# Gated convolution mixer block followed by a top-4 mixture of experts

A Trainium2 kernel in Tile, and a series of changes to it. Each change is traced through the code, then its result is given.

The first phase computes modulation vectors, a gated mixer with two causal convolutions and matmuls on split high and low operands, layer norms and the router, which selects 4 of 32 experts for each of 256 tokens. The second phase walks 32 expert positions: experts 0 and 1 come first, and the other 30 follow an order that `rank` writes into `oc` from the token counts. At each position SyncE loads 12 weight tiles, TensorE gathers tokens by a 0/1 matrix and runs `up` and `down` in units of 32 tokens, and VectorE and ScalarE apply `swiglu`, the gates and the sums into `acc`. Seventeen weight tiles form a ring whose members are handed out again, and, past the first 17, a load is skipped when its expert has no tokens. Tile's dependencies order the engines, and `tc.If` on the counts skips the unused units.

## The inputs

The reference program's inputs, by name, type and shape:

~~~text
x: float32 [1, 256, 1024]
c: float32 [1, 1024]
ada_w: float32 [1, 1024, 6144]
ada_b: float32 [1, 6144]
w_in: float32 [1, 1024, 7168]
b_in: float32 [1, 7168]
conv_a_w: float32 [1, 31, 1024]
conv_a_b: float32 [1, 1024]
ln_a_g: float32 [1, 1024]
ln_a_b: float32 [1, 1024]
conv_b_w: float32 [1, 3, 1024]
w_pa: float32 [1, 1024, 1024]
b_pa: float32 [1, 1024]
w_pb: float32 [1, 1024, 1024]
w_o: float32 [1, 1024, 1024]
ln1_g: float32 [1, 1024]
ln1_b: float32 [1, 1024]
router_w: float32 [1, 1024, 32]
router_b: float32 [1, 32]
w1: float32 [1, 32, 1024, 2048]
b1: float32 [1, 32, 2048]
w2: float32 [1, 32, 1024, 1024]
b2: float32 [1, 32, 1024]
ln2_g: float32 [1, 1024]
ln2_b: float32 [1, 1024]
~~~

## The kernel

This version passes the check below. Parts that the changes do not touch are left out, as marked.

~~~python
import numpy as np
from contextlib import ExitStack
import concourse.bass as bass
import concourse.tile as tile
from concourse import mybir
from concourse.masks import make_identity
from concourse._compat import with_exitstack
F32 = mybir.dt.float32
F32R = mybir.dt.float32r
BF16 = mybir.dt.bfloat16
I32 = mybir.dt.int32
AF = mybir.ActivationFunctionType
ALU = mybir.AluOpType
AX = mybir.AxisListType
PSUM = bass.MemoryType.PSUM
ENG = mybir.EngineType
D = 1024
SEQ = 256
KT = D // 128
NT = SEQ // 128
NE = 32
CONV_A = 31
CONV_B = 3
PADA, PADB = CONV_A - 1, CONV_B - 1
SLOT = 32
NUNIT = SEQ // SLOT
KSTEP = 4
MAIN = 5
ALPHA = 2.0 ** 0.25
EPS = 1e-5
LIMIT = 7.0
SW_ALPHA = 1.702
BIG = 3.0e38
WBUFS = 12
XBUFS = 5
_PK = [("b_in", 56), ("conv_a_w", 8 * CONV_A), ("conv_a_b", 8), ("ln_a_g", 8),
       ("ln_a_b", 8), ("conv_b_w", 8 * CONV_B), ("b_pa", 8), ("router_w", 8 * NE)]
OFF = {}
# ... lines 39 to 41 left out
    _o += _w
NPK = _o
FIXED = 2
_N = NE - FIXED
_RANKS = [_N - 1, _N - 2, _N - 3]
for _i in range(_N // 3 - 1):
    _RANKS += [_i, _N - 3 - _N // 3 - _i, _N - 4 - _i]
def _plan():
    e = np.arange(NE, dtype=np.float32)
    free = e >= FIXED
    mul, add = np.where(free, NE, 0), np.where(free, NE - 1 - e, -1)
    rank_at = np.concatenate([np.full(FIXED, -1), _RANKS])
    fixed = np.diag(np.where(free, 0, 1))
    rows = [np.broadcast_to(v, (NE, NE)) for v in (mul, add, rank_at)] + [fixed]
    return np.concatenate(rows + [v[:, None] for v in (mul, add, e)], axis=1).astype(np.float32)
A_VAL, A_GATE, GB, GC, HB, Z_GA, Z_GB = range(7)
CONV_STEP = {A_VAL: 5, A_GATE: 5, GC: 4, HB: 2, GB: 5, Z_GB: 6, None: 6, Z_GA: 6}
def _view(tile_, shape, off=0, dtype=F32):
    n = int(np.prod(shape))
    a = tile_[:, off:off + (n // 2 if dtype == BF16 else n)]
    if dtype != F32:
        a = a.bitcast(dtype)
    if len(shape) == 1:
        return a
    return a.rearrange("p (a b) -> p a b", a=shape[0])
class Banks:
    def __init__(self, banks):
        self.banks, self.n = banks, 0
    def tile(self, shape, dtype, name=None, tag=None):
        self.n += 1
        a = self.banks[self.n % len(self.banks)][0:shape[0], 0:int(np.prod(shape[1:]))]
        if len(shape) == 2:
            return a
        names = "abc"[:len(shape) - 1]
        return a.rearrange(f"p ({' '.join(names)}) -> p {' '.join(names)}",
                           **{c: shape[k + 1] for k, c in enumerate(names)})
@with_exitstack
def mixer_moe_kernel(ctx, tc, x, cond, packed, ada_w, w_in, w_pa, w_pb, w_o, ln1, ln2, router_b, w1, b1, w2, b2, plan, out):
    nc = tc.nc
    ctx.enter_context(tc.manual_schedule())
    wpool = ctx.enter_context(tc.tile_pool(name="wpool", bufs=WBUFS))
    keep = ctx.enter_context(tc.tile_pool(name="keep", bufs=1))
    state = {"pools": [wpool] * WBUFS, "n": 0, "ring": None}
    def wtile():
        pools, n = state["pools"], state["n"]
        state["n"] += 1
        ring = state["ring"]
        if ring is not None and n >= len(pools):
            return ring[n % len(pools)]
        t = pools[n % len(pools)].tile([128, 2048], F32, name="wchunk")
        if ring is not None:
            ring.append(t)
        return t
    def wload(src):
        w = wtile()
        if len(src.shape) == 3:
            nc.sync.dma_start(w.rearrange("p (k f) -> p k f", k=src.shape[1]), src)
        else:
            nc.sync.dma_start(w, src)
        return w
    pc_ = keep.tile([128, 56], F32, name="pc_")
    nc.sync.dma_start(pc_, cond)
    c_in, ada_b = pc_[:, 0:8], pc_[:, 8:56]
    b1c = keep.tile([128, NE * 16], F32, name="b1c")
    identf = keep.tile([128, 128], F32, name="identf")
    make_identity(nc, identf)
    identb = keep.tile([128, 128], BF16, name="identb")
    nc.vector.tensor_copy(identb, identf)
    slot_id = keep.tile([128, 2, 4, SLOT], F32, name="slot_id")
    nc.gpsimd.iota(slot_id, pattern=[[SLOT, 2], [0, 4], [1, SLOT]], base=1, channel_multiplier=0,
                   allow_small_or_imprecise_dtypes=True)
    tri = keep.tile([128, 128], BF16, name="tri")
    onesb = keep.tile([128, 128], BF16, name="onesb")
    nc.vector.memset(onesb, 1.0)
    epsc = keep.tile([128, 1], F32, name="epsc")
    nc.vector.memset(epsc, EPS)
    modT = keep.tile([128, 48], F32, name="modT")
    rb = keep.tile([128, NE], F32, name="rb")
    csr = keep.tile([128, KT, 32], F32, name="csr")
    posm = keep.tile([128, NT, NE], F32, name="posm")
    gates = keep.tile([128, NT, NE], F32, name="gates")
    gpart = keep.tile([128, NT, NE, 3], BF16, name="gpart")
    counts = keep.tile([128, NE], I32, name="counts")
    lg = keep.tile([128, NT, NE + 4], F32, name="lg")
    nc.gpsimd.memset(lg, BIG)
    plan_ = keep.tile([NE, 4 * NE + 3], F32, name="plan_")
    cf = keep.tile([NE, NE], F32, name="cf")
    cc = keep.tile([NE, 1], F32, name="cc")
    oc = keep.tile([128, 2, NE], I32, name="oc")
    pos_c = [keep.tile([128, NT], F32, name=f"pos{i}") for i in range(2)]
    gate_c = [keep.tile([128, NT, 3], BF16, name=f"gate{i}") for i in range(2)]
    b1_c = [keep.tile([128, 16], F32, name=f"b1_{i}") for i in range(2)]
    m8s = [keep.tile([128, 8], F32, name=f"m8_{t}") for t in range(NT)]
    sel = keep.tile([128, NT, NE], BF16, name="sel")
    slot = [keep.tile([128, n], F32, name=f"slot{i}") for i, n in
# ... lines 137 to 143 left out
    X = _view(slot[1], (NT, D))
# ... lines 145 to 150 left out
    def ln_stats(pool, pieces, tag):
        st = pool.tile([128, len(pieces), 6], F32, name=f"st{tag}")
        for i, p in enumerate(pieces):
            nc.vector.bn_stats(st[:, i, :], p)
        return ln_finish(pool, st, tag)
    def ln_finish(pool, st, tag):
        mv = pool.tile([128, 2], F32, name=f"mv{tag}")
        nc.vector.bn_aggr(mv, st)
        rstd = pool.tile([128, 1], F32, name=f"rstd{tag}")
        nc.scalar.activation(rstd, mv[:, 1:2], AF.Sqrt, bias=epsc)
        nc.vector.reciprocal(rstd, rstd)
        return mv[:, 0:1], rstd
    def halves(a):
        return [a[:, 0:512], a[:, 512:1024]]
    def split(hi, lo, src, eng):
        nc.scalar.copy(hi, src)
        eng.tensor_tensor(lo, src, hi.bitcast(F32), op=ALU.subtract)
    def ada_mm(pp, v, ch):
        pm = pp.tile([128, 128], F32, name="pm", tag="c")
        for kh in range(2):
            w = wload(ada_w[4 * v + 2 * ch + kh])
            for k in range(4):
                for g in range(4):
                    nc.tensor.matmul(pm[32 * g:32 * g + 32, :], csr[:, 4 * kh + k, :],
                                     w[:, k * 512 + g * 128: k * 512 + g * 128 + 128],
                                     start=(kh == 0 and k == 0), stop=(kh == 1 and k == 3), skip_group_check=True)
        return pm
    def ada_out(pp, sm, v, ch, pm, bias=0.0):
        ms = sm.tile([128, 2, 128], F32, name="ms", tag="sg")
        nc.scalar.copy(ms[:, 0, :], pm)
        pt = pp.tile([128, 4, 32], F32, name="pt", tag="c")
        nc.tensor.transpose(pt.rearrange("p g r -> p (g r)"), ms[:, 0, :], identf)
        i = 8 * v + 4 * ch
        nc.vector.scalar_tensor_tensor(modT[:, i:i + 4], pt[:, :, 0], bias, ada_b[:, i:i + 4], op0=ALU.add, op1=ALU.add)
    def ada2_mm(pp, v):
        pm = pp.tile([128, 2, 128], F32, name="pm2", tag="c")
# ... lines 187 to 194 left out
    def ada2_out(pp, sm, v, pm, bias=0.0):
        ms = sm.tile([128, 2, 128], F32, name="ms", tag="sg")
        nc.scalar.copy(ms, pm)
        pt = pp.tile([128, 2, 4, 32], F32, name="pt2", tag="c")
        for c in range(2):
            nc.tensor.transpose(pt[:, c].rearrange("p g r -> p (g r)"), ms[:, c, :], identf)
        i = 8 * v
        nc.vector.scalar_tensor_tensor(modT[:, i:i + 8].rearrange("p (g c) -> p c g", c=2), pt[:, :, :, 0], bias,
                                       ada_b[:, i:i + 8].rearrange("p (g c) -> p c g", c=2), op0=ALU.add, op1=ALU.add)
    def bcast_vec(pp, v, dst):
        for h in range(2):
            pb = pp.tile([128, 4, 128], F32, name="pb", tag="c")
            for k in range(4):
                c = 8 * v + 4 * h + k
                nc.tensor.matmul(pb[:, k, :], modT[:, c:c + 1].to_broadcast([128, 128]), identf, start=True, stop=True)
            nc.scalar.copy(dst[:, h * 512:(h + 1) * 512], pb.rearrange("p k c -> p (k c)"))
    xstack = ctx.enter_context(ExitStack())
    with ExitStack() as p1:
        sm = p1.enter_context(tc.tile_pool(name="sm", bufs=2))
        pk = sm.tile([128, NPK], F32, name="pk", bufs=1)
        def par(name, i=0, n=1):
            return pk[:, OFF[name] + i: OFF[name] + i + n]
        wstack = ExitStack()
        fr = wstack.enter_context(tc.tile_pool(name="fr", bufs=1))
        pcs = wstack.enter_context(tc.tile_pool(name="pcs", bufs=2))
        fry_stack = ExitStack()
        fry = fry_stack.enter_context(tc.tile_pool(name="fry", bufs=1))
        psz = p1.enter_context(tc.tile_pool(name="psz", bufs=4, space=PSUM))
        psm = p1.enter_context(tc.tile_pool(name="psm", bufs=4, space=PSUM))
        cs = sm.tile([128, KT], F32, name="cs", bufs=1)
# ... lines 225 to 227 left out
        rowi = sm.tile([128, 128], F32, name="rowi", tag="t1", bufs=4)
# ... lines 229 to 234 left out
        for t in range(NT):
            for h in range(2):
                tp = psz.tile([128, 4, 128], F32, name="tpx", tag="z")
# ... lines 238 to 240 left out
        uh = fr.tile([128, KT, SEQ], F32R, name="uh")
        ul = fr.tile([128, KT, SEQ], F32R, name="ul")
        yh = fry.tile([128, KT, SEQ], F32R, name="yh")
        yl = fry.tile([128, KT, SEQ], F32R, name="yl")
# ... lines 245 to 259 left out
        def conv_taps(b):
            def first(b):
                nc.vector.tensor_scalar(cv[:, b, :], ya[:, b, 0:SEQ], par("conv_a_w", b * CONV_A),
                                        par("conv_a_b", b), op0=ALU.mult, op1=ALU.add)
            def tap(b, k):
                nc.vector.scalar_tensor_tensor(cv[:, b, :], ya[:, b, k:k + SEQ], par("conv_a_w", b * CONV_A + k),
                                               cv[:, b, :], op0=ALU.mult, op1=ALU.add)
            for bb in (b - 1, b):
                conv.append(lambda bb=bb: first(bb))
            for k in range(1, CONV_A):
                for bb in (b - 1, b):
                    conv.append(lambda bb=bb, k=k: tap(bb, k))
        def drain(n):
            for _ in range(min(n, len(conv))):
                conv.pop(0)()
        def ev_gate(dst):
            def f(b, ps, bias):
                nc.scalar.activation(dst[:, b % 2, :], ps, AF.Sigmoid, bias=bias)
            return f
        def ev_copy(dst):
            def f(b, ps, bias):
                nc.scalar.activation(dst[:, b % 2, :], ps, AF.Identity, bias=bias)
            return f
        def ev_aval(gate):
            def f(b, ps, bias):
                nc.vector.scalar_tensor_tensor(ya[:, b, PADA:], ps, bias, gate[:, b % 2, :], op0=ALU.add, op1=ALU.mult)
                if b % 2:
                    conv_taps(b)
            return f
        def ev_hb(gcs):
            def f(b, ps, bias):
                p = sm.tile([128, PADB + SEQ], F32, name="pp")
                nc.gpsimd.memset(p[:, 0:PADB], 0.0)
                nc.vector.scalar_tensor_tensor(p[:, PADB:], ps, bias, gcs[:, b % 2, :], op0=ALU.add, op1=ALU.mult)
                nc.vector.tensor_scalar(yb[:, b, :], p[:, 0:SEQ], par("conv_b_w", b * CONV_B), None, op0=ALU.mult)
                for k in range(1, CONV_B):
                    nc.vector.scalar_tensor_tensor(yb[:, b, :], p[:, k:k + SEQ], par("conv_b_w", b * CONV_B + k),
                                                   yb[:, b, :], op0=ALU.mult, op1=ALU.add)
            return f
        def ev_gb(b, ps, bias):
            nc.vector.scalar_tensor_tensor(yb[:, b, :], ps, bias, yb[:, b, :], op0=ALU.add, op1=ALU.mult)
            split(yh[:, b, :], yl[:, b, :], yb[:, b, :], nc.vector)
        def ev_pb(sig):
            def f(b, ps, bias):
                nc.vector.tensor_tensor(mT[:, b, :], ps, sig[:, b % 2, :], op=ALU.mult)
            return f
        def ev_zga(b, ps, bias):
            nc.scalar.activation(sga[:, b, :], ps, AF.Sigmoid, bias=bias)
        def ev_pa(b, ps, bias):
            t_ = sm.tile([128, SEQ], F32, name="pat", tag="t1", bufs=4)
            nc.vector.scalar_tensor_tensor(t_, ps, par("b_pa", b), sga[:, b, :], op0=ALU.add, op1=ALU.mult)
            nc.vector.tensor_tensor(mT[:, b, :], mT[:, b, :], t_, op=ALU.add)
            split(uh[:, b, :], ul[:, b, :], mT[:, b, :], nc.vector)
        sga = _view(slot[1], (KT, SEQ))
        def split_w(w, j, n):
            hi = pcs.tile([128, KT, 128], F32R, name="whi")
            lo = pcs.tile([128, KT, 128], F32R, name="wlo")
            split(hi, lo, w.rearrange("p (k c) -> p k c", k=KT)[:, :, j * 128:(j + 1) * 128],
                  nc.vector if n % 4 == 3 else nc.gpsimd)
            return hi, lo
        items = []
        def section(sec, c, ev):
            for j in range(2):
                items.append(("blk", w_in[4 * sec + c], j, 2 * c + j, (uh, ul), ev, sec))
        def section_y(src, c, ev):
            for j in range(2):
                items.append(("blk", src[c], j, 2 * c + j, (yh, yl), ev, None))
        def hook(f):
            items.append(("hook", f))
        def aux():
            return sm.tile([128, 2, SEQ], F32, name="aux")
        cell = {}
        def lazy(ev, key):
            return lambda b, ps, bias: ev(cell[key])(b, ps, bias)
# ... lines 334 to 350 left out
        def ln_mean():
            drain(10000)
            onesd = sm.tile([128, 128], F32, name="onesd", bufs=1)
            nc.gpsimd.memset(onesd, 1.0 / D)
            pmu = psm.tile([128, SEQ], F32, name="pmu", tag="c")
            for b in range(KT):
                nc.tensor.matmul(pmu, onesd, cv[:, b, :], start=(b == 0), stop=(b == KT - 1))
            cell["onesd"], cell["pmu"] = onesd, pmu
        def ln_center(b0, b1):
            for b in range(b0, b1):
                nc.vector.tensor_tensor(cv[:, b, :], cv[:, b, :], cell["pmu"], op=ALU.subtract)
                sq = sm.tile([128, SEQ], F32, name="sq", tag="t1", bufs=4)
                nc.scalar.activation(sq, cv[:, b, :], AF.Square)
                cell["sq", b] = sq
        def ln_var(b0, b1):
            if b0 == 0:
                cell["pvar"] = psm.tile([128, SEQ], F32, name="pvar", tag="c")
            for b in range(b0, b1):
                nc.tensor.matmul(cell["pvar"], cell["onesd"], cell["sq", b], start=(b == 0), stop=(b == KT - 1))
        def ln_rstd():
            rs = sm.tile([128, SEQ], F32, name="rs", tag="rr", bufs=3)
            v = sm.tile([128, SEQ], F32, name="rv", tag="rr", bufs=3)
            t_ = sm.tile([128, SEQ], F32, name="rt", tag="rr", bufs=3)
# ... lines 374 to 381 left out
        def ln_norm(b0, b1):
            for b in range(b0, b1):
                nc.vector.tensor_tensor(cv[:, b, :], cv[:, b, :], cell["rs"], op=ALU.mult)
            for b in range(b0, b1):
                nc.vector.tensor_scalar(cv[:, b, :], cv[:, b, :], par("ln_a_g", b), par("ln_a_b", b),
                                        op0=ALU.mult, op1=ALU.add)
        def ln_silu(b0, b1):
            for b in range(b0, b1):
                sg = sm.tile([128, SEQ], F32, name="sgm", tag="t1", bufs=4)
                nc.scalar.activation(sg, cv[:, b, :], AF.Sigmoid)
                nc.vector.tensor_tensor(cv[:, b, :], cv[:, b, :], sg, op=ALU.mult)
                cell["sg", b] = sg
        def ln_split(b0, b1):
            for b in range(b0, b1):
                split(yh[:, b, :], yl[:, b, :], cv[:, b, :], nc.vector if b % 2 else nc.gpsimd)
# ... lines 397 to 420 left out
        LOOK = 2
        ready = {}
        loaded = {}
        def prepare(n):
            if n >= len(blks):
                return
            _, src, j, b, ops, ev, sec = blks[n]
            if j == 0:
                loaded["w"] = wload(src)
            ready[n] = split_w(loaded["w"], j, n)
# ... lines 431 to 433 left out
        for it in items:
# ... lines 435 to 439 left out
            ps = psz.tile([128, SEQ], F32, name="zps", tag="z")
# ... lines 441 to 450 left out
        wop = wstack.enter_context(tc.tile_pool(name="wop", bufs=2))
        g1b = _view(slot[3], (D,))
        lnw = _view(slot[2], (2, D))
        mvr = [sm.tile([128, 2], F32, name=f"mvr{t}", bufs=1) for t in range(NT)]
        rsr = [sm.tile([128, 1], F32, name=f"rsr{t}", bufs=1) for t in range(NT)]
        stats = [sm.tile([128, 4, 6], F32, name=f"str{t}", bufs=1) for t in range(NT)]
        wo = {}
        def prep_wo(n):
# ... lines 459 to 464 left out
            hi = pool.tile([128, 4, 256], F32R, name="whi")
            lo = pool.tile([128, 4, 256], F32R, name="wlo")
# ... lines 467 to 478 left out
        for c in range(4):
            ps = [psz.tile([128, SEQ], F32, name=f"yps{t}", tag="z") for t in range(NT)]
# ... lines 481 to 491 left out
            gy = [sm.tile([128, 256], F32, name="gy", tag="t1", bufs=4) for t in range(NT)]
# ... lines 493 to 508 left out
        xpool = xstack.enter_context(tc.tile_pool(name="xpool", bufs=XBUFS, side="right", reuse_waits="tile"))
        late = p1.enter_context(tc.tile_pool(name="late", bufs=1, reuse_waits="tile"))
        u2T = late.tile([128, KT, SEQ], F32, name="u2T")
        st2 = [sm.tile([128, 2, 6], F32, name=f"stu{t}", bufs=1) for t in range(NT)]
        mv2 = [sm.tile([128, 2], F32, name=f"mvu{t}", bufs=1) for t in range(NT)]
        rs2 = [sm.tile([128, 1], F32, name=f"rsu{t}", bufs=1) for t in range(NT)]
        nb2 = [sm.tile([128, 1], F32, name=f"nbu{t}", bufs=1) for t in range(NT)]
        nbr = sm.tile([128, 1], F32, name="nbr", bufs=1)
        tpn = {}
        HS = [slice(0, 512), slice(512, 1024)]
        def stats_u(t):
            for h in range(2):
                nc.vector.bn_stats(st2[t][:, h, :], X[:, t, HS[h]])
            nc.vector.bn_aggr(mv2[t], st2[t])
        def scale_u(t):
            nc.vector.reciprocal(rs2[t], rs2[t])
            nc.vector.scalar_tensor_tensor(nb2[t], mv2[t][:, 0:1], -1.0, rs2[t], op0=ALU.mult, op1=ALU.mult)
        def u2_a(t):
            for h in range(2):
# ... lines 528 to 531 left out
                tp = psz.tile([128, 4, 128], F32, name="tpn", tag="z")
# ... lines 533 to 545 left out
        def x1_a(h):
            nc.vector.scalar_tensor_tensor(X[:, 0, HS[h]], X[:, 0, HS[h]], mvr[0][:, 0:1], lnw[:, 0, HS[h]],
                                           op0=ALU.subtract, op1=ALU.mult)
# ... lines 549 to 574 left out
        pl = psm.tile([128, SEQ], F32, name="pl", tag="c")
# ... lines 576 to 579 left out
        def sub(eng, out_, a_, b_):
            eng.tensor_tensor(out_, a_, b_, op=ALU.subtract)
        sub(nc.gpsimd, n1[:, 0, :], n1[:, 0, :], npart[0][:, 0, :])
        nc.vector.tensor_copy(npart[0][:, 1, :], n1[:, 1, :])
        ls = sm.tile([128, SEQ], F32, name="ls", bufs=1)
# ... lines 585 to 590 left out
        NP = NE + 4
        for t in range(NT):
            plt = psm.tile([128, 4, NE], F32, name="plt", tag="c")
            nc.tensor.transpose(plt.rearrange("p g e -> p (g e)"), ls[:, t * 128:(t + 1) * 128], identf)
            l4 = sm.tile([128, NE], F32, name="l4")
            nc.vector.tensor_reduce(l4, plt.rearrange("p g e -> p e g"), axis=AX.X, op=ALU.add)
            nc.vector.tensor_tensor(lg[:, t, 0:NE], l4, rb, op=ALU.add)
        for t in range(NT):
            nc.vector.max(m8s[t], lg[:, t, :])
        rps = []
        for t in range(NT):
            rp = sm.tile([128, NP], F32, name="rp")
            nc.vector.match_replace(rp, m8s[t], lg[:, t, :], -BIG)
            rps.append(rp)
        for t in range(NT):
            nc.vector.tensor_tensor(sel[:, t, :], rps[t][:, 0:NE], lg[:, t, 0:NE], op=ALU.not_equal)
        pc = psm.tile([128, NT + 1, NE], F32, name="pc", tag="c")
        nc.tensor.matmul(pc[:, 0, :], tri, sel[:, 0, :], start=True, stop=True)
        nc.tensor.matmul(pc[:, 1, :], onesb, sel[:, 0, :], start=True, stop=False)
        nc.tensor.matmul(pc[:, 1, :], tri, sel[:, 1, :], start=False, stop=True)
        nc.tensor.matmul(pc[:, 2, :], onesb, sel[:, 0, :], start=True, stop=False)
        nc.tensor.matmul(pc[:, 2, :], onesb, sel[:, 1, :], start=False, stop=True)
        sub(nc.vector, npart[2][:, 1, 0:512], n1[:, 1, 0:512], npart[1][:, 1, 0:512])
        nc.vector.tensor_tensor(posm, pc[:, 0:NT, :], sel, op=ALU.mult)
        nc.vector.tensor_copy(counts, pc[:, NT, :])
        nc.scalar.copy(cf, pc[0:NE, NT, :])
        pcc = psm.tile([NE, 1], F32, name="pcc", tag="c")
        for t in range(NT):
            nc.tensor.matmul(pcc, sel[:, t, :], onesb[:, 0:1], start=(t == 0), stop=(t == NT - 1))
        nc.scalar.copy(cc, pcc)
    def softmax(sm):
        dl = sm.tile([128, NT, NE], F32, name="dl", bufs=1)
        for t in range(NT):
            nc.vector.tensor_scalar(dl[:, t, :], lg[:, t, 0:NE], m8s[t][:, 4:5], 0.0, op0=ALU.subtract, op1=ALU.min)
        sg = sm.tile([128, NT, NE], F32, name="esg", bufs=1)
        nc.scalar.activation(sg, dl, AF.Sigmoid)
        nc.vector.tensor_scalar(dl, sg, -1.0, 1.0, op0=ALU.mult, op1=ALU.add)
        nc.vector.tensor_tensor(sg, sg, sel, op=ALU.mult)
        nc.vector.reciprocal(dl, dl)
        nc.vector.tensor_tensor(sg, sg, dl, op=ALU.mult)
        ssum = sm.tile([128, NT], F32, name="ssum", bufs=1)
        nc.vector.tensor_reduce(ssum, sg, axis=AX.X, op=ALU.add)
        nc.vector.reciprocal(ssum, ssum)
        nc.vector.tensor_tensor(gates, sg, ssum[:, :, None].to_broadcast([128, NT, NE]), op=ALU.mult)
        gr = sm.tile([128, NT, NE], F32, name="gr", bufs=1)
        nc.scalar.copy(gpart[:, :, :, 0], gates)
        nc.vector.tensor_tensor(gr, gates, gpart[:, :, :, 0], op=ALU.subtract)
        nc.scalar.copy(gpart[:, :, :, 1], gr)
        nc.vector.tensor_tensor(gpart[:, :, :, 2], gr, gpart[:, :, :, 1], op=ALU.subtract)
    with ExitStack() as p2:
        one = p2.enter_context(tc.tile_pool(name="one", bufs=1, reuse_waits="tile"))
        sm = p2.enter_context(tc.tile_pool(name="sm2", bufs=1, reuse_waits="tile"))
        psb = p2.enter_context(tc.tile_pool(name="psb", bufs=1, space=PSUM))
        state["pools"] = [wpool] * WBUFS + [xpool] * XBUFS
        state["n"] = 0
        state["ring"] = []
        ph = [psb.tile([128, 512], F32, name=f"ph{i}") for i in range(4)]
        py = [psb.tile([128, 512], F32, name=f"py{i}") for i in range(2)]
        px = psb.tile([128, 512], F32, name="px")
        pcm = psb.tile([128, 512], F32, name="pcm")
        ph.append(py[1])
        pcb = [py[0], py[1], px, pcm]
        spare = Banks([px, pcm])
        wide = (2, 2, 2, 2, 1, 1)
        dds = [one.tile([128, NT, n, 4 * SLOT], BF16, name=f"dd{i}") for i, n in enumerate(wide)]
        xts = [one.tile([128, KT, n, SLOT], F32, name=f"xt{i}") for i, n in enumerate((2, 2, 2, 1))]
        acts = [one.tile([128, 4, 2, SLOT], F32, name=f"act{i}") for i in range(MAIN)]
        ys = [one.tile([128, D], F32, name=f"ys{i}") for i in range(2)]
        cms = [one.tile([128, NT * 128], F32, name=f"cm{i}") for i in range(2)]
        nc.gpsimd.memset(ys[1], 0.0)
        yt = [one.tile([128, 256], F32, name=f"yt{i}") for i in range(2)]
        cm_extra = acts[2].rearrange("p a b c -> p (a b c)")
        g2g = one.tile([128, 256], F32, name="g2g")
        def place(e, u):
            i, at = (e % 2, e % 2) if u < 2 else (u // 2 * 2 + e % 2, 1 + u // 2)
            return dds[i][:, :, u % 2], xts[at][:, :, u % 2]
        def gather(e, i, at, u, n):
            for t in range(NT):
                dst = dds[i][:, t, 0:n].rearrange("p u (g s) -> p u g s", g=4)
                if u == 0:
                    nc.vector.tensor_scalar(dst, slot_id[:, 0:n], pos_c[e % 2][:, t:t + 1], None, op0=ALU.is_equal)
                else:
                    nc.vector.tensor_scalar(dst, slot_id[:, 0:n], float(u * SLOT), pos_c[e % 2][:, t:t + 1],
                                            op0=ALU.add, op1=ALU.is_equal)
            yield
            pv = px[:, 0:KT * n * SLOT].rearrange("p (k u s) -> p k u s", k=KT, u=n)
            for kt in range(KT):
                for t in range(NT):
                    for c in range(3):
                        nc.tensor.matmul(pv[:, kt], npart[c][:, t, kt * 128:(kt + 1) * 128],
                                         dds[i][:, t, 0:n, 0:SLOT], start=(t == 0 and c == 0), stop=(t == 1 and c == 2))
            for op, v in ((ALU.mult, modT[:, 32:40]), (ALU.add, modT[:, 24:32])):
                xt = xts[at][:, :, 0:n]
                nc.vector.tensor_tensor(xt, pv if op is ALU.mult else xt,
                                        v[:, :, None, None].to_broadcast([128, KT, n, SLOT]), op=op)
            yield
        def up(e, u, w, kt, i, xt=None):
            if xt is None:
                xt = place(e, u)[1]
            for g in range(4):
                nc.tensor.matmul(ph[i][32 * g:32 * g + 32, :], xt[:, kt], w[kt][:, g * 512:(g + 1) * 512],
                                 start=(kt == 0), stop=(kt == KT - 1), skip_group_check=True)
        def turn(i, at):
            hs = xts[at].rearrange("p k u s -> p (k u s)")
            nc.scalar.copy(hs, ph[i])
            pt = ph[i].rearrange("p (f g s) -> p f g s", f=4, g=4)
            for f in range(4):
                nc.tensor.transpose(pt[:, f].rearrange("p g s -> p (g s)"), hs[:, f * 128:(f + 1) * 128], identf)
        def swiglu(e, i, to=None):
            pt = ph[i].rearrange("p (f g s) -> p f g s", f=4, g=4)
            hb = sm.tile([128, 4, 4, SLOT], F32, name="hb")
            glu, lin = hb[:, :, 0:2, :], hb[:, :, 2:4, :]
            b1v = b1_c[e % 2].rearrange("p (f g) -> p f g", f=4)[:, :, :, None].to_broadcast([128, 4, 4, SLOT])
            nc.vector.tensor_tensor(hb, pt, b1v, op=ALU.add)
            nc.vector.tensor_scalar(glu, glu, LIMIT, None, op0=ALU.min)
            sg = sm.tile([128, 4, 2, SLOT], F32, name="sg")
            nc.scalar.activation(sg, glu, AF.Sigmoid, scale=SW_ALPHA)
            nc.vector.tensor_scalar(lin, lin, LIMIT, -LIMIT, op0=ALU.min, op1=ALU.max)
            nc.vector.scalar_tensor_tensor(lin, lin, 1.0, glu, op0=ALU.add, op1=ALU.mult)
            nc.vector.tensor_tensor(acts[i if to is None else to], lin, sg, op=ALU.mult)
        def down(e, dd, w, i, to, cm, block=None, gain=None, then=None):
            act, y, out_, m = acts[i], py[i % 2], yt[i % 2], 128
            r = slice(0, 128)
            if block is not None:
                m, r = 32, slice(32 * block, 32 * block + 32)
            for t in range(NT):
                nc.tensor.matmul(pcm[r, t * 128:(t + 1) * 128], dd[:, t, 0:m], identb, start=True, stop=True)
            for t in range(NT):
                nc.tensor.matmul(pcm[:, NT * 128:NT * 128 + 3], dd[:, t], gate_c[e % 2][:, t, :],
                                 start=(t == 0), stop=(t == NT - 1))
            gs = sm.tile([128, 1], F32, name="gs")
            nc.vector.tensor_reduce(gs, pcm[:, NT * 128:NT * 128 + 3], axis=AX.X, op=ALU.add)
            nc.scalar.copy(cm[r, :], pcm[r, 0:NT * 128])
            for kt in range(KT):
                for g in range(4):
                    o = (kt % 2) * 1024 + g * 256
                    nc.tensor.matmul(y[32 * g:32 * g + 32, 0:256], act[:, kt % 4, kt // 4, :],
                                     w[8 + kt // 2][:, o:o + 256], start=(kt == 0), stop=(kt == KT - 1),
                                     skip_group_check=True)
            if then:
                then()
            if gain is None:
                nc.scalar.activation(out_, y[:, 0:256], AF.Copy, scale=gs)
            else:
                nc.vector.scalar_tensor_tensor(out_, y[:, 0:256], gs, gain, op0=ALU.mult, op1=ALU.mult)
            if block is not None:
                for g in range(4):
                    nc.vector.tensor_copy(to[r, g * 256:(g + 1) * 256], out_[32 * g:32 * g + 32, :])
        def unit_down(e, u, w, gain=None, then=None):
            if u == 1:
                nc.vector.memset(cms[1], 0.0)
            down(e, place(e, u)[0], w, u, ys[u > 0], cms[u > 0], (u - 1) if u else e % 4, gain, then)
        def combine(i, dst):
            for t in range(NT):
                for h in range(2):
                    nc.tensor.matmul(pcb[2 * t + h], cms[i][:, t * 128:(t + 1) * 128], ys[i][:, h * 512:h * 512 + 512],
                                     start=True, stop=True)
                    if dst is not None:
                        a = dst[:, t, h * 512:h * 512 + 512]
                        nc.vector.tensor_tensor(a, a, pcb[2 * t + h], op=ALU.add)
        def extra(e, w, n, u=MAIN):
            if u == NUNIT:
                return
            with tc.If(n > u * SLOT):
                i = 3 - e % 2
                for _ in gather(e, i, 2, u, 1):
                    pass
                for kt in range(KT):
                    up(e, u, w, kt, 3, xts[2][:, :, 0])
                turn(3, 2)
                swiglu(e, 3, 0)
                down(e, dds[i][:, :, 0], w, 0, None, cm_extra)
                for t in range(NT):
                    for g in range(4):
                        r = slice(32 * g, 32 * g + 32)
                        nc.tensor.matmul(pcb[g][:, 0:256], cm_extra[r, t * 128:(t + 1) * 128], yt[0][r, :],
                                         start=True, stop=True)
                    for g in range(4):
                        a = acc[:, t, g * 256:(g + 1) * 256]
                        nc.vector.tensor_tensor(a, a, pcb[g][:, 0:256], op=ALU.add)
                extra(e, w, n, u + 1)
                if u == MAIN:
                    for _ in gather(e, 2 + e % 2, 2, 2, 2):
                        pass
        def nested(n, f, u=1):
            if u < MAIN:
                with tc.If(n > u * SLOT):
                    f(u)
                    nested(n, f, u + 1)
        def bias_term(b2c):
            gatesT = sm.tile([NE, NT, 128], F32, name="gatesT", tag="sg")
            for t in range(NT):
                pg = spare.tile([NE, 128], F32)
                nc.tensor.transpose(pg, gates[:, t, :], identf)
                nc.vector.tensor_copy(gatesT[:, t, :], pg)
            for half in range(2):
                hs_ = slice(half * 512, half * 512 + 512)
                for t in range(NT):
                    pa = spare.tile([128, 512], F32)
                    nc.tensor.matmul(pa, gatesT[:, t, :], b2c[:, hs_], start=True, stop=True)
                    nc.vector.tensor_tensor(acc[:, t, hs_], acc[:, t, hs_], pa, op=ALU.add)
        def value(a, top, engines):
            return nc.values_load(a, engines=engines, min_val=0, max_val=top,
                                  skip_runtime_bounds_check_because="an expert, or how many tokens it has")
        def counts_of(e):
            a = counts[0:1, e:e + 1] if e < FIXED else oc[0:1, 1, e:e + 1]
            if e >= FIXED:
                which[e] = value(oc[0:1, 0, e:e + 1], NE - 1, (ENG.DVE,))
            return value(a, SEQ, (ENG.PE, ENG.Activation, ENG.DVE)), value(a, SEQ, (ENG.PE,))
        def fetch_positions(e):
            i = e if e < FIXED else which[e]
            nc.vector.tensor_copy(pos_c[e % 2], posm[:, :, bass.ds(i, 1)].rearrange("p t a -> p (t a)"))
        def fetch(e):
            i = e if e < FIXED else which[e]
            nc.vector.tensor_copy(gate_c[e % 2], gpart[:, :, bass.ds(i, 1), :].rearrange("p t a c -> p (t a) c"))
            nc.vector.tensor_copy(b1_c[e % 2], b1c[:, bass.ds(i * 16, 16)])
        def weights(e):
            if e < FIXED:
                i, n = e, None
            else:
                i, n = (value(oc[0:1, v, e:e + 1], (NE - 1, SEQ)[v], (ENG.SP,)) for v in range(2))
            w = []
            for k in range(12):
                if k < KT:
                    src = w1[bass.ds(i, 1), k * 128:(k + 1) * 128, :].rearrange("a p f -> p a f")
                else:
                    src = w2[bass.ds(i, 1), (k - KT) * 256:(k - KT + 1) * 256, :].rearrange("a (k p) f -> p (a k) f", p=128)
                t = wtile()
                always = 12 * e + k < WBUFS + XBUFS
                if e < FIXED and not always and n is None:
                    n = value(counts[0:1, e:e + 1], SEQ, (ENG.SP,))
                nc.sync.dma_start(t.rearrange("p (k f) -> p k f", k=src.shape[1]), src, cond=None if always else n > 0)
                w.append(t)
            return w
        def rank():
            mul, add, at, fixed = (plan_[:, i * NE:(i + 1) * NE] for i in range(4))
            kr = sm.tile([NE, NE], F32, name="kr")
            kc = sm.tile([NE, 1], F32, name="kc")
            rk = sm.tile([NE, 1], F32, name="rk")
            nc.vector.tensor_tensor(kr, cf, mul, op=ALU.mult)
            nc.vector.tensor_scalar(kc, cc, plan_[:, 4 * NE:4 * NE + 1], plan_[:, 4 * NE + 1:4 * NE + 2],
                                    op0=ALU.mult, op1=ALU.add)
            nc.vector.tensor_tensor(kr, kr, add, op=ALU.add)
            nc.vector.tensor_scalar(kr, kr, kc, None, op0=ALU.is_gt)
            nc.vector.tensor_reduce(rk, kr, axis=AX.X, op=ALU.add)
            nc.vector.scalar_tensor_tensor(kr, at, rk, fixed, op0=ALU.is_equal, op1=ALU.add)
            def finish():
                po = ph[2][:, 0:2 * NE].rearrange("p (a e) -> p a e", a=2)
                for i, v in enumerate((plan_[:, 4 * NE + 2:4 * NE + 3], cc)):
                    nc.tensor.matmul(po[:, i, :], v.to_broadcast([NE, 128]), kr, start=True, stop=True)
                nc.vector.tensor_copy(oc, po)
            return finish
        def more_places(e):
            with tc.If(ns[e][0] > 2 * SLOT):
                for _ in gather(e, 2 + e % 2, 2, 2, 2):
                    pass
                with tc.If(ns[e][0] > 4 * SLOT):
                    for _ in gather(e, 4 + e % 2, 3, 4, 1):
                        pass
# ... lines 850 to 852 left out
        next(start)
        nc.vector.tensor_tensor(npart[2][:, 1, 512:], n1[:, 1, 512:], npart[1][:, 1, 512:], op=ALU.subtract)
        next(start)
        nc.gpsimd.memset(acc, 0.0)
        ns = {0: counts_of(0)}
        more_places(0)
        ns[1] = counts_of(1)
        for e in range(NE):
            last = e == NE - 1
            n, npe = ns[e]
            w = weights(e)
            if e == 2:
                b2w = wtile()
                nc.sync.dma_start(b2w[0:NE, 0:D], b2)
            if not last:
                fetch_positions(e + 1)
                following = gather(e + 1, (e + 1) % 2, (e + 1) % 2, 0, 2)
                next(following)
            if e == 0:
                ordered = rank()
                softmax(sm)
                fetch(0)
            extra(e, w, n)
            if last:
                bcast_vec(spare, 5, g2b)
                for g in range(4):
                    r = slice(32 * g, 32 * g + 32)
                    nc.vector.tensor_copy(g2g[r, :], g2b[r, g * 256:(g + 1) * 256])
                nc.vector.tensor_tensor(ys[0][0:96, :], ys[0][0:96, :], g2b[0:96, :], op=ALU.mult)
                for i, dst in enumerate((ln2g, ln2b)):
                    nc.sync.dma_start(dst, ln2[i:i + 1, :].to_broadcast([128, D]))
            for kt in range(KT):
                up(e, 0, w, kt, 0)
                if e == 0 and kt == 3:
                    ordered()
                if e and kt == 1:
                    if e % 4 == 0:
                        combine(0, acc)
                    with tc.If(ns[e - 1][0] > SLOT):
                        combine(1, acc)
                if kt % KSTEP == KSTEP - 1:
                    def more(u):
                        for k in range(kt - KSTEP + 1, kt + 1):
                            up(e, u, w, k, u)
                    nested(npe, more)
                if kt == 5 and e + 2 < NE:
                    ns[e + 2] = counts_of(e + 2)
            turn(0, e % 2)
            nested(n, lambda u: turn(u, 2 if u % 2 else e % 2))
            swiglu(e, 0)
            if not last:
                next(following)
                more_places(e + 1)
                with tc.If(n > SLOT):
                    swiglu(e, 1)
                    with tc.If(n > 4 * SLOT):
                        swiglu(e, 4)
                unit_down(e, 0, w)
                def unit(u):
                    if u + 1 < 4:
                        with tc.If(n > (u + 1) * SLOT):
                            swiglu(e, u + 1)
                    unit_down(e, u, w)
                nested(n, unit)
                fetch(e + 1)
            else:
                def unit(u):
                    if u < 4:
                        swiglu(e, u)
                    unit_down(e, u, w)
                with tc.If(n > SLOT):
                    with tc.If(n > 4 * SLOT):
                        swiglu(e, 4)
                    nested(n, unit)
                    combine(1, acc)
                def fold():
                    for t in range(NT):
                        nc.vector.tensor_tensor(acc[:, t, :], acc[:, t, :], g2b, op=ALU.mult)
                    for t in range(NT):
                        nc.vector.scalar_tensor_tensor(X[:, t, :], X[:, t, :], ALPHA, acc[:, t, :],
                                                       op0=ALU.mult, op1=ALU.add)
# ... lines 934 to 936 left out
        so = [one.tile([128, 2, 6], F32, name=f"so{t}") for t in range(NT)]
        mo = [one.tile([128, 2], F32, name=f"mo{t}") for t in range(NT)]
        ro = [one.tile([128, 1], F32, name=f"ro{t}") for t in range(NT)]
        nbo = one.tile([128, 1], F32, name="nbo")
        HS = [slice(0, 512), slice(512, 1024)]
# ... lines 942 to 969 left out
def _chunks(w, cols):
    n = w.shape[1] // cols
    return np.ascontiguousarray(w.reshape(KT, 128, n, cols).transpose(2, 1, 0, 3)).reshape(n, 128, KT * cols)
def _cols(v):
    return v.reshape(-1, 128).T
def kernel(**inputs):
# ... lines 976 to 1013 left out
    for name, v in arrays.items():
        v = np.ascontiguousarray(v)
        feed[f"in_{name}_dram"] = v
        args.append(nc.dram_tensor(f"in_{name}_dram", v.shape, mybir.dt.from_np(v.dtype), kind="ExternalInput").ap())
    o = nc.dram_tensor("out_0_dram", (1, SEQ, D), F32, kind="ExternalOutput").ap()
# ... lines 1019 to 1023 left out
~~~

## The check

Each version is built for the chip and then run in the instruction-level simulator with its race detector on. The run must end, and the outputs must be finite and agree with the reference within bounds. A version can fail by a data race (a PSUM bank conflict among them), a semaphore race, a deadlock, NaN or inf, wrong values, a read of memory that it has not written, or a refusal by the build. The simulator fills memory that was never written with NaN and refuses most reads of bytes that still belong to an earlier tile. Tile gives a tile its slot at its first write; tiles of one tag take their slots in the order in which the code first writes them, while other ready work may be reordered; a deadlock over slots is found when the kernel is built.

## Change 1, to the kernel above

~~~diff
--- before.py
+++ after.py
@@ -42,10 +42,9 @@
     _o += _w
 NPK = _o
 FIXED = 2
-_N = NE - FIXED
-_RANKS = [_N - 1, _N - 2, _N - 3]
-for _i in range(_N // 3 - 1):
-    _RANKS += [_i, _N - 3 - _N // 3 - _i, _N - 4 - _i]
+_RANKS = [NE - FIXED - 1, NE - FIXED - 2]
+for _i in range((NE - FIXED - 2) // 2):
+    _RANKS += [_i, NE - FIXED - 3 - _i]
 def _plan():
     e = np.arange(NE, dtype=np.float32)
     free = e >= FIXED
@@ -619,19 +618,19 @@
             nc.tensor.matmul(pcc, sel[:, t, :], onesb[:, 0:1], start=(t == 0), stop=(t == NT - 1))
         nc.scalar.copy(cc, pcc)
     def softmax(sm):
-        dl = sm.tile([128, NT, NE], F32, name="dl", bufs=1)
         for t in range(NT):
-            nc.vector.tensor_scalar(dl[:, t, :], lg[:, t, 0:NE], m8s[t][:, 4:5], 0.0, op0=ALU.subtract, op1=ALU.min)
-        sg = sm.tile([128, NT, NE], F32, name="esg", bufs=1)
-        nc.scalar.activation(sg, dl, AF.Sigmoid)
-        nc.vector.tensor_scalar(dl, sg, -1.0, 1.0, op0=ALU.mult, op1=ALU.add)
-        nc.vector.tensor_tensor(sg, sg, sel, op=ALU.mult)
-        nc.vector.reciprocal(dl, dl)
-        nc.vector.tensor_tensor(sg, sg, dl, op=ALU.mult)
-        ssum = sm.tile([128, NT], F32, name="ssum", bufs=1)
-        nc.vector.tensor_reduce(ssum, sg, axis=AX.X, op=ALU.add)
-        nc.vector.reciprocal(ssum, ssum)
-        nc.vector.tensor_tensor(gates, sg, ssum[:, :, None].to_broadcast([128, NT, NE]), op=ALU.mult)
+            dl = sm.tile([128, NE], F32, name="dl")
+            nc.vector.tensor_scalar(dl, lg[:, t, 0:NE], m8s[t][:, 4:5], 0.0, op0=ALU.subtract, op1=ALU.min)
+            sg = sm.tile([128, NE], F32, name="esg")
+            nc.scalar.activation(sg, dl, AF.Sigmoid)
+            om = sm.tile([128, NE], F32, name="eom")
+            nc.vector.tensor_scalar(om, sg, -1.0, 1.0, op0=ALU.mult, op1=ALU.add)
+            nc.vector.reciprocal(om, om)
+            nc.vector.tensor_tensor(sg, sg, om, op=ALU.mult)
+            ssum = sm.tile([128, 1], F32, name="ssum")
+            nc.vector.scalar_tensor_tensor(sg, sg, 1.0, sel[:, t, :], op0=ALU.mult, op1=ALU.mult, accum_out=ssum)
+            nc.vector.reciprocal(ssum, ssum)
+            nc.vector.tensor_scalar(gates[:, t, :], sg, ssum, None, op0=ALU.mult)
         gr = sm.tile([128, NT, NE], F32, name="gr", bufs=1)
         nc.scalar.copy(gpart[:, :, :, 0], gates)
         nc.vector.tensor_tensor(gr, gates, gpart[:, :, :, 0], op=ALU.subtract)
@@ -643,12 +642,11 @@
         psb = p2.enter_context(tc.tile_pool(name="psb", bufs=1, space=PSUM))
         state["pools"] = [wpool] * WBUFS + [xpool] * XBUFS
         state["n"] = 0
-        state["ring"] = []
         ph = [psb.tile([128, 512], F32, name=f"ph{i}") for i in range(4)]
         py = [psb.tile([128, 512], F32, name=f"py{i}") for i in range(2)]
         px = psb.tile([128, 512], F32, name="px")
         pcm = psb.tile([128, 512], F32, name="pcm")
-        ph.append(py[1])
+        ph.append(pcm)
         pcb = [py[0], py[1], px, pcm]
         spare = Banks([px, pcm])
         wide = (2, 2, 2, 2, 1, 1)
@@ -806,7 +804,7 @@
             nc.vector.tensor_copy(b1_c[e % 2], b1c[:, bass.ds(i * 16, 16)])
         def weights(e):
             if e < FIXED:
-                i, n = e, None
+                i, n = e, value(counts[0:1, e:e + 1], SEQ, (ENG.SP,)) if e else None
             else:
                 i, n = (value(oc[0:1, v, e:e + 1], (NE - 1, SEQ)[v], (ENG.SP,)) for v in range(2))
             w = []
@@ -816,9 +814,7 @@
                 else:
                     src = w2[bass.ds(i, 1), (k - KT) * 256:(k - KT + 1) * 256, :].rearrange("a (k p) f -> p (a k) f", p=128)
                 t = wtile()
-                always = 12 * e + k < WBUFS + XBUFS
-                if e < FIXED and not always and n is None:
-                    n = value(counts[0:1, e:e + 1], SEQ, (ENG.SP,))
+                always = e == 0 or e == 1 and k < WBUFS + XBUFS - 12
                 nc.sync.dma_start(t.rearrange("p (k f) -> p k f", k=src.shape[1]), src, cond=None if always else n > 0)
                 w.append(t)
             return w
@@ -834,12 +830,10 @@
             nc.vector.tensor_scalar(kr, kr, kc, None, op0=ALU.is_gt)
             nc.vector.tensor_reduce(rk, kr, axis=AX.X, op=ALU.add)
             nc.vector.scalar_tensor_tensor(kr, at, rk, fixed, op0=ALU.is_equal, op1=ALU.add)
-            def finish():
-                po = ph[2][:, 0:2 * NE].rearrange("p (a e) -> p a e", a=2)
-                for i, v in enumerate((plan_[:, 4 * NE + 2:4 * NE + 3], cc)):
-                    nc.tensor.matmul(po[:, i, :], v.to_broadcast([NE, 128]), kr, start=True, stop=True)
-                nc.vector.tensor_copy(oc, po)
-            return finish
+            po = spare.tile([128, 2, NE], F32)
+            for i, v in enumerate((plan_[:, 4 * NE + 2:4 * NE + 3], cc)):
+                nc.tensor.matmul(po[:, i, :], v.to_broadcast([NE, 128]), kr, start=True, stop=True)
+            nc.vector.tensor_copy(oc, po)
         def more_places(e):
             with tc.If(ns[e][0] > 2 * SLOT):
                 for _ in gather(e, 2 + e % 2, 2, 2, 2):
@@ -855,6 +849,7 @@
         next(start)
         nc.gpsimd.memset(acc, 0.0)
         ns = {0: counts_of(0)}
+        rank()
         more_places(0)
         ns[1] = counts_of(1)
         for e in range(NE):
@@ -869,7 +864,6 @@
                 following = gather(e + 1, (e + 1) % 2, (e + 1) % 2, 0, 2)
                 next(following)
             if e == 0:
-                ordered = rank()
                 softmax(sm)
                 fetch(0)
             extra(e, w, n)
@@ -883,8 +877,6 @@
                     nc.sync.dma_start(dst, ln2[i:i + 1, :].to_broadcast([128, D]))
             for kt in range(KT):
                 up(e, 0, w, kt, 0)
-                if e == 0 and kt == 3:
-                    ordered()
                 if e and kt == 1:
                     if e % 4 == 0:
                         combine(0, acc)
@@ -899,15 +891,15 @@
                     ns[e + 2] = counts_of(e + 2)
             turn(0, e % 2)
             nested(n, lambda u: turn(u, 2 if u % 2 else e % 2))
+            with tc.If(n > 4 * SLOT):
+                swiglu(e, 4)
             swiglu(e, 0)
             if not last:
                 next(following)
-                more_places(e + 1)
                 with tc.If(n > SLOT):
                     swiglu(e, 1)
-                    with tc.If(n > 4 * SLOT):
-                        swiglu(e, 4)
                 unit_down(e, 0, w)
+                more_places(e + 1)
                 def unit(u):
                     if u + 1 < 4:
                         with tc.If(n > (u + 1) * SLOT):
@@ -921,8 +913,6 @@
                         swiglu(e, u)
                     unit_down(e, u, w)
                 with tc.If(n > SLOT):
-                    with tc.If(n > 4 * SLOT):
-                        swiglu(e, 4)
                     nested(n, unit)
                     combine(1, acc)
                 def fold():
~~~

The change reorders the expert ranks, makes `softmax` per token tile, stops setting `state["ring"]` to a list, makes `ph[4]` alias `pcm`, and moves `rank`, `swiglu(e, 4)` and `more_places`. Two things are to be checked: whether every `wtile()` tile read by `up` and `down` has been written when its conditional DMA is skipped, and whether `swiglu(e, 4)` reads `pcm` before anything overwrites it.

`state` begins with `"ring": None`, and the diff removes the line that replaces it by a list, so `if ring is not None and n >= len(pools):` is false and every `wtile()` call makes a new `wchunk`. Of the 12 + 5 = 17 buffers, expert 0 takes the 12 of `wpool` and expert 1 takes the 5 of `xpool` with `k` 0 to 4. Its `k` = 5 gets a buffer of an expert-0 weight, and from there `always` is false.

An expert that no token selects has `n` = 0, so its load writes nothing. `up(e, 0, w, kt, 0)` stands outside every `tc.If` and reads `w[5]` at `kt` = 5: bytes of the earlier tile, which the simulator refuses. On a chip they are finite weights, and `gs` = 0 cancels them; only the simulator's rule is broken.

`up` writes `pcm` for unit 4 from `kt` = 3, after `combine(0, acc)` at `kt` = 1. The moved `swiglu(e, 4)` precedes `unit_down(e, 0, w)`, so that place holds. The run stops at the `wchunk` read.

Verdict: it reads memory that it has not written, or goes out of bounds.

Result: the version read memory that it had not written, or went out of bounds.

~~~text
RuntimeError: Attempt to read data for sbuf tensor wchunk_5152 (id: 436) accessed memory that's potentially conflicting with
  - wchunk_3932 (line 90, id: 386)
~~~

## Change 2, to the kernel above

~~~diff
--- before.py
+++ after.py
@@ -619,19 +619,19 @@
             nc.tensor.matmul(pcc, sel[:, t, :], onesb[:, 0:1], start=(t == 0), stop=(t == NT - 1))
         nc.scalar.copy(cc, pcc)
     def softmax(sm):
-        dl = sm.tile([128, NT, NE], F32, name="dl", bufs=1)
         for t in range(NT):
-            nc.vector.tensor_scalar(dl[:, t, :], lg[:, t, 0:NE], m8s[t][:, 4:5], 0.0, op0=ALU.subtract, op1=ALU.min)
-        sg = sm.tile([128, NT, NE], F32, name="esg", bufs=1)
-        nc.scalar.activation(sg, dl, AF.Sigmoid)
-        nc.vector.tensor_scalar(dl, sg, -1.0, 1.0, op0=ALU.mult, op1=ALU.add)
-        nc.vector.tensor_tensor(sg, sg, sel, op=ALU.mult)
-        nc.vector.reciprocal(dl, dl)
-        nc.vector.tensor_tensor(sg, sg, dl, op=ALU.mult)
-        ssum = sm.tile([128, NT], F32, name="ssum", bufs=1)
-        nc.vector.tensor_reduce(ssum, sg, axis=AX.X, op=ALU.add)
-        nc.vector.reciprocal(ssum, ssum)
-        nc.vector.tensor_tensor(gates, sg, ssum[:, :, None].to_broadcast([128, NT, NE]), op=ALU.mult)
+            dl = sm.tile([128, NE], F32, name="dl")
+            nc.vector.tensor_scalar(dl, lg[:, t, 0:NE], m8s[t][:, 4:5], 0.0, op0=ALU.subtract, op1=ALU.min)
+            sg = sm.tile([128, NE], F32, name="esg")
+            nc.scalar.activation(sg, dl, AF.Sigmoid)
+            om = sm.tile([128, NE], F32, name="eom")
+            nc.vector.tensor_scalar(om, sg, -1.0, 1.0, op0=ALU.mult, op1=ALU.add)
+            nc.vector.reciprocal(om, om)
+            nc.vector.tensor_tensor(sg, sg, om, op=ALU.mult)
+            ssum = sm.tile([128, 1], F32, name="ssum")
+            nc.vector.scalar_tensor_tensor(sg, sg, 1.0, sel[:, t, :], op0=ALU.mult, op1=ALU.mult, accum_out=ssum)
+            nc.vector.reciprocal(ssum, ssum)
+            nc.vector.tensor_scalar(gates[:, t, :], sg, ssum, None, op0=ALU.mult)
         gr = sm.tile([128, NT, NE], F32, name="gr", bufs=1)
         nc.scalar.copy(gpart[:, :, :, 0], gates)
         nc.vector.tensor_tensor(gr, gates, gpart[:, :, :, 0], op=ALU.subtract)
@@ -835,7 +835,7 @@
             nc.vector.tensor_reduce(rk, kr, axis=AX.X, op=ALU.add)
             nc.vector.scalar_tensor_tensor(kr, at, rk, fixed, op0=ALU.is_equal, op1=ALU.add)
             def finish():
-                po = ph[2][:, 0:2 * NE].rearrange("p (a e) -> p a e", a=2)
+                po = spare.tile([128, 2, NE], F32)
                 for i, v in enumerate((plan_[:, 4 * NE + 2:4 * NE + 3], cc)):
                     nc.tensor.matmul(po[:, i, :], v.to_broadcast([NE, 128]), kr, start=True, stop=True)
                 nc.vector.tensor_copy(oc, po)
~~~

The change computes `softmax` one token tile at a time, taking the sum through `accum_out`, and places the result tile `po` of `rank` in a `spare` bank instead of `ph[2]`. Two things are to be checked: whether the bank that `spare.tile` returns in `finish` holds no live data at that point, and whether `ssum` receives the sum of the selected weights for each token.

`spare` hands out `px` or `pcm`, and `finish` runs at `e == 0`, `kt == 3`. Each completed gather reads `px` out in its `ALU.mult` line; `following` has had one `next`, which writes only `dds`. In `extra`, `down` reads `pcm` into `gs` and `cm`, and the adds read out `pcb`. `combine` runs only under `if e and kt == 1` or at or after the last position, and `ph[4]` is `py[1]`. Either bank is therefore free. The two matmuls fill disjoint halves of 64 columns; by the PSUM page of the Trainium skill a starting matmul clears bits, not data. `tensor_copy(oc, po)` follows, before `counts_of(2)` at `kt == 5`.

Column 4 of `m8s[t]` is the top logit, because four columns of `lg` hold `BIG`. With differences at most 0, `sg` is at most 0.5, `om` at least 0.5, and their quotient is the exponential. The fused line multiplies by `sel[:, t, :]`, 0 or 1, and `accum_out=ssum` sums the 32 products. The top expert contributes 1, so the reciprocal is finite. With one buffer per tag, the second `t` waits for the first's last reader, which needs nothing later.

Verdict: it passes the check.

Result: the version passed the check.

## Change 3, on top of change 2

~~~diff
--- before.py
+++ after.py
@@ -42,10 +42,9 @@
     _o += _w
 NPK = _o
 FIXED = 2
-_N = NE - FIXED
-_RANKS = [_N - 1, _N - 2, _N - 3]
-for _i in range(_N // 3 - 1):
-    _RANKS += [_i, _N - 3 - _N // 3 - _i, _N - 4 - _i]
+_RANKS = [NE - FIXED - 1, NE - FIXED - 2]
+for _i in range((NE - FIXED - 2) // 2):
+    _RANKS += [_i, NE - FIXED - 3 - _i]
 def _plan():
     e = np.arange(NE, dtype=np.float32)
     free = e >= FIXED
@@ -81,17 +80,11 @@
     ctx.enter_context(tc.manual_schedule())
     wpool = ctx.enter_context(tc.tile_pool(name="wpool", bufs=WBUFS))
     keep = ctx.enter_context(tc.tile_pool(name="keep", bufs=1))
-    state = {"pools": [wpool] * WBUFS, "n": 0, "ring": None}
+    state = {"pools": [wpool] * WBUFS, "n": 0}
     def wtile():
-        pools, n = state["pools"], state["n"]
+        pool = state["pools"][state["n"] % len(state["pools"])]
         state["n"] += 1
-        ring = state["ring"]
-        if ring is not None and n >= len(pools):
-            return ring[n % len(pools)]
-        t = pools[n % len(pools)].tile([128, 2048], F32, name="wchunk")
-        if ring is not None:
-            ring.append(t)
-        return t
+        return pool.tile([128, 2048], F32, name="wchunk")
     def wload(src):
         w = wtile()
         if len(src.shape) == 3:
@@ -643,12 +636,11 @@
         psb = p2.enter_context(tc.tile_pool(name="psb", bufs=1, space=PSUM))
         state["pools"] = [wpool] * WBUFS + [xpool] * XBUFS
         state["n"] = 0
-        state["ring"] = []
         ph = [psb.tile([128, 512], F32, name=f"ph{i}") for i in range(4)]
         py = [psb.tile([128, 512], F32, name=f"py{i}") for i in range(2)]
         px = psb.tile([128, 512], F32, name="px")
         pcm = psb.tile([128, 512], F32, name="pcm")
-        ph.append(py[1])
+        ph.append(pcm)
         pcb = [py[0], py[1], px, pcm]
         spare = Banks([px, pcm])
         wide = (2, 2, 2, 2, 1, 1)
@@ -806,7 +798,7 @@
             nc.vector.tensor_copy(b1_c[e % 2], b1c[:, bass.ds(i * 16, 16)])
         def weights(e):
             if e < FIXED:
-                i, n = e, None
+                i, n = e, value(counts[0:1, e:e + 1], SEQ, (ENG.SP,)) if e else None
             else:
                 i, n = (value(oc[0:1, v, e:e + 1], (NE - 1, SEQ)[v], (ENG.SP,)) for v in range(2))
             w = []
@@ -816,9 +808,7 @@
                 else:
                     src = w2[bass.ds(i, 1), (k - KT) * 256:(k - KT + 1) * 256, :].rearrange("a (k p) f -> p (a k) f", p=128)
                 t = wtile()
-                always = 12 * e + k < WBUFS + XBUFS
-                if e < FIXED and not always and n is None:
-                    n = value(counts[0:1, e:e + 1], SEQ, (ENG.SP,))
+                always = e == 0 or e == 1 and k < WBUFS + XBUFS - 12
                 nc.sync.dma_start(t.rearrange("p (k f) -> p k f", k=src.shape[1]), src, cond=None if always else n > 0)
                 w.append(t)
             return w
@@ -834,12 +824,10 @@
             nc.vector.tensor_scalar(kr, kr, kc, None, op0=ALU.is_gt)
             nc.vector.tensor_reduce(rk, kr, axis=AX.X, op=ALU.add)
             nc.vector.scalar_tensor_tensor(kr, at, rk, fixed, op0=ALU.is_equal, op1=ALU.add)
-            def finish():
-                po = spare.tile([128, 2, NE], F32)
-                for i, v in enumerate((plan_[:, 4 * NE + 2:4 * NE + 3], cc)):
-                    nc.tensor.matmul(po[:, i, :], v.to_broadcast([NE, 128]), kr, start=True, stop=True)
-                nc.vector.tensor_copy(oc, po)
-            return finish
+            po = spare.tile([128, 2, NE], F32)
+            for i, v in enumerate((plan_[:, 4 * NE + 2:4 * NE + 3], cc)):
+                nc.tensor.matmul(po[:, i, :], v.to_broadcast([NE, 128]), kr, start=True, stop=True)
+            nc.vector.tensor_copy(oc, po)
         def more_places(e):
             with tc.If(ns[e][0] > 2 * SLOT):
                 for _ in gather(e, 2 + e % 2, 2, 2, 2):
@@ -855,6 +843,7 @@
         next(start)
         nc.gpsimd.memset(acc, 0.0)
         ns = {0: counts_of(0)}
+        rank()
         more_places(0)
         ns[1] = counts_of(1)
         for e in range(NE):
@@ -869,7 +858,6 @@
                 following = gather(e + 1, (e + 1) % 2, (e + 1) % 2, 0, 2)
                 next(following)
             if e == 0:
-                ordered = rank()
                 softmax(sm)
                 fetch(0)
             extra(e, w, n)
@@ -883,8 +871,6 @@
                     nc.sync.dma_start(dst, ln2[i:i + 1, :].to_broadcast([128, D]))
             for kt in range(KT):
                 up(e, 0, w, kt, 0)
-                if e == 0 and kt == 3:
-                    ordered()
                 if e and kt == 1:
                     if e % 4 == 0:
                         combine(0, acc)
@@ -899,15 +885,15 @@
                     ns[e + 2] = counts_of(e + 2)
             turn(0, e % 2)
             nested(n, lambda u: turn(u, 2 if u % 2 else e % 2))
+            with tc.If(n > 4 * SLOT):
+                swiglu(e, 4)
             swiglu(e, 0)
             if not last:
                 next(following)
-                more_places(e + 1)
                 with tc.If(n > SLOT):
                     swiglu(e, 1)
-                    with tc.If(n > 4 * SLOT):
-                        swiglu(e, 4)
                 unit_down(e, 0, w)
+                more_places(e + 1)
                 def unit(u):
                     if u + 1 < 4:
                         with tc.If(n > (u + 1) * SLOT):
@@ -921,8 +907,6 @@
                         swiglu(e, u)
                     unit_down(e, u, w)
                 with tc.If(n > SLOT):
-                    with tc.If(n > 4 * SLOT):
-                        swiglu(e, 4)
                     nested(n, unit)
                     combine(1, acc)
                 def fold():
~~~

The change reorders the ranks, drops the reused ring of weight tiles so `wtile` allocates each time, makes `ph[4]` alias `pcm`, and moves `rank`, `swiglu(e, 4)` and `more_places`. Two things are to be checked: whether `ph[4]` is consumed before `down` or `spare` writes `pcm`, and whether `up` and `down` read only written `wchunk` bytes when `n > 0` is false.

`up` writes `ph[4]`, now `pcm`, from the `kt` = 3 step. `combine(0, acc)`, which writes `pcm` through `pcb`, comes at `kt` = 1. `rank()` takes its `spare` bank before the expert loop, and `bcast_vec(spare, 5, g2b)` comes before the `up` loop. After `turn`, the moved `swiglu(e, 4)` reads `pcm` ahead of `swiglu(e, 0)` and of `unit_down(e, 0, w)`, whose `down` overwrites it. This place holds.

`wtile` now ends in `return pool.tile([128, 2048], F32, name="wchunk")`, a new tile at each call over 12 + 5 = 17 buffers. Expert 0 uses 12 and expert 1 uses the other 5 with `k` 0 to 4; at `k` = 5 a `wpool` buffer returns that holds expert 0's weights. There `always` is false and the load carries `n > 0`. For an expert without tokens the load is skipped and the tile stays unwritten.

`npe` guards only `nested(npe, more)`; `up(e, 0, w, kt, 0)` is unconditional and reads `w[5]`, whose bytes still belong to the earlier `wchunk`. The simulator refuses this. A chip would use finite stale weights, cancelled by a zero gate.

Verdict: it reads memory that it has not written, or goes out of bounds.

Result: the version read memory that it had not written, or went out of bounds.

~~~text
RuntimeError: Attempt to read data for sbuf tensor wchunk_5152 (id: 436) accessed memory that's potentially conflicting with
  - wchunk_3932 (line 87, id: 386)
~~~

## Change 4, to the kernel above

~~~diff
--- before.py
+++ after.py
@@ -643,12 +643,11 @@
         psb = p2.enter_context(tc.tile_pool(name="psb", bufs=1, space=PSUM))
         state["pools"] = [wpool] * WBUFS + [xpool] * XBUFS
         state["n"] = 0
-        state["ring"] = []
         ph = [psb.tile([128, 512], F32, name=f"ph{i}") for i in range(4)]
         py = [psb.tile([128, 512], F32, name=f"py{i}") for i in range(2)]
         px = psb.tile([128, 512], F32, name="px")
         pcm = psb.tile([128, 512], F32, name="pcm")
-        ph.append(py[1])
+        ph.append(pcm)
         pcb = [py[0], py[1], px, pcm]
         spare = Banks([px, pcm])
         wide = (2, 2, 2, 2, 1, 1)
@@ -668,9 +667,9 @@
             for t in range(NT):
                 dst = dds[i][:, t, 0:n].rearrange("p u (g s) -> p u g s", g=4)
                 if u == 0:
-                    nc.vector.tensor_scalar(dst, slot_id[:, 0:n], pos_c[e % 2][:, t:t + 1], None, op0=ALU.is_equal)
+                    nc.vector.tensor_scalar(dst, slot_id[:, 0:n], posm[:, t, e:e + 1], None, op0=ALU.is_equal)
                 else:
-                    nc.vector.tensor_scalar(dst, slot_id[:, 0:n], float(u * SLOT), pos_c[e % 2][:, t:t + 1],
+                    nc.vector.tensor_scalar(dst, slot_id[:, 0:n], float(u * SLOT), posm[:, t, e:e + 1],
                                             op0=ALU.add, op1=ALU.is_equal)
             yield
             pv = px[:, 0:KT * n * SLOT].rearrange("p (k u s) -> p k u s", k=KT, u=n)
~~~

The change makes `gather` compare against `posm[:, t, e:e + 1]` instead of `pos_c`, makes `ph[4]` alias `pcm`, and no longer sets `state["ring"]` to a list. Two things are to be checked: whether every weight tile that `up` and `down` read is written when its load is skipped, and whether index `e` in `posm` selects the expert whose weights `weights(e)` loads.

With its assignment removed, `state["ring"]` stays `None`, so `wtile()` makes a new `wchunk` at each call. The 17 buffers are used up by expert 0's 12 tiles and expert 1's first 5. At `k` = 5, `12 * e + k` is 17, so `always` is false, and the new tile takes a `wpool` buffer of expert 0 with a load under `n > 0`. For an expert with no tokens nothing is written. `up(e, 0, w, kt, 0)` has no `tc.If` and reads `w[5]`, bytes still owned by the earlier tile, which the simulator refuses. A chip would multiply finite old weights by a zero gate, so this breach concerns the simulator alone.

`weights(e)` loads expert `oc[0:1, 0, e:e + 1]` once `e >= FIXED`, and `fetch_positions` indexes `posm` by the same `which[e]`. `posm[:, t, e:e + 1]` names expert number `e` instead, so from `e` = 2 tokens meet another expert's weights. That second fault harms a chip too, but it shows only when outputs are compared. For `e` 0 and 1 the index is right, and the refused read can already occur at `e` = 1, before any comparison.

Verdict: it reads memory that it has not written, or goes out of bounds.

Result: the version read memory that it had not written, or went out of bounds.

~~~text
RuntimeError: Attempt to read data for sbuf tensor wchunk_5138 (id: 431) accessed memory that's potentially conflicting with
  - wchunk_3920 (line 91, id: 383)
~~~
